# A change to a kernel

A Trainium2 kernel in raw Bass. Each change is traced through the code before it is run; then its result is given, and at the end why.

## The inputs

From the reference program:

~~~python
D_MODEL = 1024
BATCH = 1
SEQ = 256
DEPTH = 2
PLE_DIM = 256
NSA_HEADS = 8
NSA_HEAD_DIM = 64
NSA_GROUPS = 2
NSA_Q_PER_GROUP = NSA_HEADS // NSA_GROUPS
CMP_BLOCK = 32
CMP_STRIDE = 16
CMP_HIDDEN = 4 * NSA_HEAD_DIM
SLC_BLOCK = 64
N_SELECT = 16
WINDOW = 512
Q_BLOCK = 128
RET_HEADS = 4
RET_HEAD_DIM = 128
RET_CHUNK = 128
ROPE_BASE = 10000.0
D_FF = 4 * D_MODEL
EPS = 1e-6
MASK_VALUE = -1e30
FORCE_SCORE = 1e4
NSA_Q_W = NSA_HEADS * NSA_HEAD_DIM
NSA_KV_W = NSA_GROUPS * NSA_HEAD_DIM
NSA_GATE_W = 3 * NSA_HEADS
RET_W = RET_HEADS * RET_HEAD_DIM
IN_SPLITS = (NSA_Q_W, NSA_KV_W, NSA_KV_W, NSA_KV_W, NSA_KV_W, NSA_KV_W, NSA_KV_W, NSA_GATE_W,
             RET_W, RET_W, RET_W, RET_W, D_MODEL, D_MODEL)
D_IN = sum(IN_SPLITS)
HEAD_DIM = 64
MIX_WIDTH = D_MODEL
SB_WIDTH = MIX_WIDTH // 2
SB_HEADS = SB_WIDTH // HEAD_DIM
SSM_WIDTH = MIX_WIDTH - SB_WIDTH
SSM_GROUP = 16
SSM_GROUPS = SSM_WIDTH // SSM_GROUP
SSM_STATE = 64
DSA_HEADS = MIX_WIDTH // HEAD_DIM
def setup_inputs(seed=0):
    out = dict(first_inputs(seed))
    for name, value in second_inputs(seed + 1).items():
        if name != "x":
            out[name + "_2"] = value
    return out
def setup_inputs(seed=0):
    import zlib
    import numpy as np
    out = dict(_drawn_inputs(seed))
    spreads = {}
    factors = {'nsa_q_norm': 3.943,
     'nsa_k_norm': 3.636,
     'cmp_pos_k': 6.391,
     'cmp_pos_v': 2.844,
     'norm_ple': 3.099,
     'ssm_log_dt_2': 45.424,
     'ssm_lam_re_2': 64.0,
     'ssm_lam_im_2': 41.56,
     'ssm_b_re_2': 58.056,
     'ssm_b_im_2': 51.784,
     'ssm_c_re_2': 50.904,
     'ssm_c_im_2': 56.312,
     'ssm_b_glu_2': 53.031}
    for name, (base, spread) in spreads.items():
        noise = np.random.default_rng([zlib.crc32(name.encode()), seed]).standard_normal(out[name].shape)
        drawn = base * np.exp(spread * noise) if base else spread * noise
        out[name] = __import__('jax').numpy.asarray(drawn.astype(out[name].dtype))
    for name, factor in factors.items():
        out[name] = (out[name] * factor).astype(out[name].dtype)
    return out
~~~

## The kernel

This version passes the check below. Parts that the changes do not touch are left out, as marked.

~~~python
from contextlib import ExitStack
import numpy as np
import concourse.bass as bass
from concourse import mybir
F32 = mybir.dt.float32
F32R = mybir.dt.float32r
ALU = mybir.AluOpType
ACT = mybir.ActivationFunctionType
AX_X = mybir.AxisListType.X
P = 128
S = 256
TT = S // P
D = 1024
KT = D // P
DEPTH = 2
DFF = 4 * D
FB = DFF // P
BANK = 512
# ... lines 19 to 25 left out
Z_RQ, Z_RK, Z_RV, Z_RG, Z_MA, Z_MB, D_IN = 1304, 1816, 2328, 2840, 3352, 4376, 5400
N_IN = -(-D_IN // BANK)
# ... lines 28 to 100 left out
TILES = [f"in{c}" for c in range(N_IN)] + ["up_nsa", "up_ret", "out0", "out1"] + _mlp_tiles("")
# ... lines 102 to 116 left out
SPLITS = [f"in{c}" for c in range(N_IN)] + ["out0", "out1"] + _mlp_tiles("") + ["gate0", "gate1"]
SPLITS2 = ["sbo0", "sbo1"] + _mlp_tiles("A.") + ["dso0", "dso1"] + _mlp_tiles("B.")
def _places(splits):
    pairs = (("work", "big"), ("tmp", "rows"))
    late = {"in0": ("work", "zb"), "in1": ("tmp", "rows"), "in2": ("work", "scr"), "in3": ("tmp", "rows"),
            "in4": ("hT", "work"), "in5": ("z0", "big"), "in6": ("scr", "zb"), "in7": ("work", "hT"),
            "in8": ("zb", "scr"), "in9": ("work", "hT"), "in10": ("zb", "hT"),
            "out0": ("work", "zb"), "out1": ("mid", "tmp"),
            "dso0": ("big", "big_a"), "dso1": ("big_b", "work")}
    first = {"ff1.0": ("scr", "z"), "A.ff1.0": ("scr", "z"), "B.ff1.0": ("scr", "b4a")}
    turn = [name for name in splits if name not in late]
    places = {name: late[name] if name in late else pairs[turn.index(name) % 2] for name in splits}
    mixed = {"sbo0": ("b4a", "b4b"), "sbo1": ("tab0", "tab1")}
    places.update((name, first[name]) for name in splits if name in first)
    places.update((name, mixed[name]) for name in splits if name in mixed)
    return places
PLACES, PLACES2 = _places(SPLITS), _places(SPLITS2)
# ... lines 134 to 136 left out
class Signal:
    def __init__(self, sem, per_layer, start=0):
        self.sem, self.per_layer, self.start = sem, per_layer, start
class Where:
    def __init__(self, layer=None):
        self.layer = layer
    def value(self, signal, n):
        if self.layer is None:
            return DEPTH * signal.per_layer + n
        return self.layer * signal.per_layer + n
class Steps:
    def __init__(self, where):
        self.where, self.count, self.last = where, {}, None
    def up(self, signal, by=1):
        self.count[signal] = self.count.get(signal, 0) + by
        self.last = signal
        return signal.sem
    def at(self, signal, n):
        return self.where.value(signal, n)
    def reached(self):
        return self.at(self.last, self.last.start + self.count[self.last])
    def check(self):
        bad = {s.sem.name: (n, s.per_layer) for s, n in self.count.items() if n != s.per_layer}
# ... lines 160 to 162 left out
        self.banks, self.names, self.ready, self.saved, self.at = banks, names, ready, saved, 0
# ... lines 164 to 171 left out
class Kit:
    def __init__(self, mm, tp, next_tile, tile_done, turn_rows, rows_by_tile, units_by_tile, rows_by_split, mlp, finish,
                 turn_token, project, next_split, wait_split, products):
        self.mm, self.tp, self.next_tile, self.tile_done = mm, tp, next_tile, tile_done
        self.turn_rows, self.rows_by_tile, self.units_by_tile = turn_rows, rows_by_tile, units_by_tile
        self.rows_by_split, self.mlp, self.finish = rows_by_split, mlp, finish
# ... lines 178 to 187 left out
def program(nc, ctx, I, out):
# ... lines 189 to 194 left out
    def sig(name, per_layer=0, start=0):
        return Signal(ctx.enter_context(nc.semaphore(name)), per_layer, start)
    ring = [sb(f"ring{i}", [P, SLOT]) for i in range(RING)]
    x = sb("x", [P, TT, D])
    hT = sb("hT", [P, KT, S])
    big = sb("big", [P, TT * D_IN])
# ... lines 201 to 204 left out
    work = sb("work", [P, 10848])
# ... lines 206 to 208 left out
    psum = ctx.enter_context(nc.psum_tensor("psum", [P, 8 * BANK], F32))
    bank = [psum[:, b * BANK:(b + 1) * BANK] for b in range(8)]
# ... lines 211 to 213 left out
    z = big[:, :].rearrange("p (t n) -> p t n", t=TT)
# ... lines 215 to 225 left out
    w_hi = {name: digits(f"w_hi_{name}", buffer, lo, HALF)
            for name, buffer, lo in (("work", "work", FB * S), ("big", "big", FB * S), ("tmp", "tmp", 0),
                                     ("rows", "rows", 0), ("hT", "hT", 0), ("zb", "work", 1536), ("scr", "scr", 0), ("mid", "work", 4096),
                                     ("z", "big", FB * S - HALF), ("z0", "big", 6 * BANK),
                                     ("big_a", "big", HALF), ("big_b", "big", 2 * HALF), ("b4a", "work", 4096),
                                     ("b4b", "work", 4096 + HALF), ("tab0", "big", 0), ("tab1", "big", HALF))}
    w_lo = [digits(f"w_lo{i}", f"ring{i}", 0, SLOT) for i in range(RING)]
    rows_t = rows[:, :].rearrange("p (t n) -> p t n", t=TT)
    gate_t = scr[:, 0:TT * D].rearrange("p (t n) -> p t n", t=TT)
    def part(lo, width, pattern=None, **sizes):
        ap = work[:, lo:lo + width]
        return ap.rearrange(pattern, **sizes) if pattern else ap
# ... lines 238 to 253 left out
    w_ple = big[:, 5392:5392 + 2 * D].rearrange("p (k n) -> p k n", k=2)
# ... lines 255 to 278 left out
    small_in = sig("small_in", 16 * 9)
    late_in = sig("late_in", 16 * 3)
    w1_in, ple_in = sig("w1_in", 16 * len(W1_PARTS)), sig("ple_in", 16)
    small_used = sig("small_used", 1, 1)
    tile_in = [sig(f"tile_in{r}", 16 * len(TILES) // RING) for r in range(RING)]
# ... lines 284 to 290 stand in the diff
    gates_ready = sig("gates_ready", 1)
    gelu_sq, gelu_arg, gelu_gate = sig("gelu_sq", 1), sig("gelu_arg", 1), sig("gelu_gate", 1)
    kc_ready = sig("kc_ready", 1)
    cmp_arg, cmp_exp, cmp_ready = sig("cmp_arg", 1), sig("cmp_exp", 1), sig("cmp_ready", 1)
    scores_ready = sig("scores_ready", 4)
# ... lines 296 to 302 left out
    out_ready, out_saved = sig("out_ready", 4), sig("out_saved", 4)
    ht_split, ht_high = sig("ht_split", 12), sig("ht_high", 4)
    turned, gained = sig("turned", 4), sig("gained", 4)
    ln_mv, x_turned = sig("ln_mv"), sig("x_turned")
    w_hi_ready = sig("w_hi_ready", 2 * len(SPLITS))
    pool_share = sum(name in POOL_SPLITS for name in SPLITS)
# ... lines 309 to 316 stand in the diff
    BATCHES = [(0, 0, 4), (1, 0, 2), (1, 2, 2)]
    def batch_heads(b):
        _, h0, nh = BATCHES[b]
        return [4 * g + h for g in range(GROUPS) for h in range(h0, h0 + nh)]
# ... lines 321 to 323 left out
    def mlp_nth(pre):
        return 1 if pre == "B." else 0
# ... lines 326 to 329 left out
    def pe_kit(pe, st, wide_, aux_, tiles, splits, places):
        tile = {"at": 0, "owed": 0}
# ... lines 332 to 338 left out
        def tp(o, in_, n=P, signal=None):
            ins = pe.transpose(o, in_, ident[0:n, 0:n])
            if signal:
                ins.then_inc(st.up(signal), 1)
            elif tile["owed"]:
                ins.then_inc(st.up(tile_used, tile["owed"]), tile["owed"])
                tile["owed"] = 0
        def next_tile(name, k, m):
            n = tile["at"]
            assert tiles[n] == name
            pe.wait_ge(tile_in[n % RING].sem, st.at(tile_in[n % RING], 16 * (n // RING + 1)))
            tile["at"] += 1
# ... lines 351 to 353 left out
        def turn_rows(names, source, ready=None, counts=(0, 0)):
            for n, name in enumerate(names):
# ... lines 356 to 360 left out
                for k in range(4):
                    lo = (4 * half + k) * P
                    tp(b[:, k * P:(k + 1) * P], source[:, t, lo:lo + P],
                       signal=aux_.ready if k == 3 else None)
        def turn_token(t, half, ready, count):
            pe.wait_ge(ready.sem, st.at(ready, count))
            o = scores[:, (2 * t + half) * BANK:(2 * t + half + 1) * BANK]
            for k in range(4):
                lo = (4 * half + k) * P
                tp(o[:, k * P:(k + 1) * P], x[:, t, lo:lo + P], signal=turned if k == 3 else None)
# ... lines 371 to 398 left out
        def units_by_tile(line, names, w, col=0):
            for n, name in enumerate(names):
                b, nth = line.next(name)
                pe.wait_ge(line.saved.sem, st.at(line.saved, nth))
                for u in range(2):
                    lo = col + (2 * n + u) * P
                    for k in range(KT):
                        mm(b[:, u * S:(u + 1) * S], w[:, k, lo:lo + P], hT[:, k, :], k == 0, k == KT - 1,
                           line.ready if u == 1 and k == KT - 1 else None)
        def wait_split(name, half):
            signal, n = lower_digits(name, splits)
# ... lines 410 to 413 left out
            lo = w_lo[(tile["at"] - 1) % RING][:, 0:k * m].rearrange("p (k n) -> p k n", k=k)
# ... lines 415 to 419 left out
        def rows_by_split(line, names, name, turned=None, counts=(0, 0), m=BANK, between=None, pieces={}):
            lo, hi = next_split(name, KT, m)
            for t, fill in enumerate(names):
# ... lines 423 to 435 left out
                if t == 0 and between:
                    between()
            tile_done()
        def mlp(pre, turns, between=None, second_token=None, between_at=3):
            def ff1_by_token():
                lo, hi = next_split(f"{pre}ff1.0", KT, BANK)
                wait_split(f"{pre}ff1.0", 1)
                for t in range(TT):
                    b, nth = wide_.next(f"{pre}f{t}")
# ... lines 445 to 452 left out
                        products(b, ht_hi[:, k, tok], ht_lo[:, k, tok], hi(k, slice(0, BANK)), lo[:, k, :], k == 0, last,
                                 wide_.ready if last else None)
                tile_done()
            def turn_hidden():
# ... lines 457 to 463 stand in the diff
                lo, hi = next_split(name, KT, BANK)
                o = []
                for q in range(2):
                    b, nth = wide_.next(f"{pre}f{2 * n + q}")
# ... lines 468 to 499 left out
            def ff2(n):
                lo, hi = next_split(f"{pre}ff2.{n}", 4, D)
                wait_split(f"{pre}ff2.{n}", 1)
                pe.wait_ge(hid_lo_ready.sem, st.at(hid_lo_ready, FB // 2 * mlp_nth(pre) + 2 * n + 2))
                for q in range(4):
                    t, c = divmod(q, 2)
                    for k in range(4):
                        last = n == 7 and k == 3
                        if n == 7 and q == between_at and k == 2 and between:
                            between()
# ... lines 510 to 523 left out
        def finish():
            assert tile["at"] == len(tiles) and not tile["owed"]
        return Kit(mm, tp, next_tile, tile_done, turn_rows, rows_by_tile, units_by_tile, rows_by_split, mlp, finish,
                   turn_token, project, next_split, wait_split, products)
    def pe_layer(pe, st):
        wide_, aux_ = wide.again(WIDE), aux.again(AUX)
        kit = pe_kit(pe, st, wide_, aux_, TILES, SPLITS, PLACES)
        mm, tp, next_tile, tile_done = kit.mm, kit.tp, kit.next_tile, kit.tile_done
        turn_rows, rows_by_tile = kit.turn_rows, kit.rows_by_tile
        def chunk(c, between=None, pieces={}):
            kit.rows_by_split(wide_, [f"c{c}t{t}" for t in range(TT)], f"in{c}", ht_split, (2, 4),
                              min(BANK, D_IN - c * BANK), between, pieces)
# ... lines 536 to 546 left out
        def turn_probs(b, n):
# ... lines 548 to 551 left out
            for k in range(4):
                lo = (4 * n + k) * P
                tp(bk[:, k * P:(k + 1) * P], rows[:, lo:lo + P], signal=aux_.ready if k == 3 else None)
# ... lines 555 to 569 left out
        def turn_pair(name, pair):
            b, nth = aux_.next(name)
            pe.wait_ge(aux_.saved.sem, st.at(aux_.saved, nth))
            for n, col in enumerate(pair):
                for t in range(TT):
                    tp(b[:, n * S + t * P:n * S + (t + 1) * P], z[:, t, col:col + P],
# ... lines 576 to 597 left out
        for t in range(TT):
            b, nth = aux_.next(f"q{t}")
            pe.wait_ge(aux_.saved.sem, st.at(aux_.saved, nth))
            for hg in range(4):
                tp(b[:, hg * P:(hg + 1) * P], qn[:, t, hg * P:(hg + 1) * P], signal=aux_.ready if hg == 3 else None)
# ... lines 603 to 623 left out
        def turn_compressed_key():
# ... lines 625 to 628 left out
            tp(b[:, 0:P], kcd.rearrange("p u d -> p (u d)"), signal=aux_.ready)
# ... lines 630 to 637 left out
        def turn_compressed_probs():
# ... lines 639 to 641 left out
            for n in range(4):
                tp(b[:, n * P:(n + 1) * P], pc[:, n // 2, 4 * (n % 2):4 * (n % 2) + 4, :].rearrange("p h n -> p (h n)"),
# ... lines 644 to 648 left out
        def turn_rotated(n):
# ... lines 650 to 654 left out
            for h in range(RH):
                lo = (Z_RQ, Z_RK)[a] + h * RD
                tp(b[:, h * P:(h + 1) * P], z[:, t, lo:lo + RD], signal=aux_.ready if h == 3 else None)
# ... lines 658 to 664 left out
        def turn_p():
            b, nth = aux_.next("pT")
            pe.wait_ge(aux_.saved.sem, st.at(aux_.saved, nth))
            for k in range(2):
                for t in range(TT):
                    tp(b[:, k * S + t * P:k * S + (t + 1) * P], p_sb[:, t, k * P:(k + 1) * P],
                       signal=aux_.ready if k == t == 1 else None)
        def turn_attended(t):
# ... lines 673 to 676 left out
            for k in range(4):
                tp(b[:, k * P:(k + 1) * P], z[:, t, Z_Q + k * P:Z_Q + (k + 1) * P],
# ... lines 679 to 708 left out
        def merge(w, xT, n, first, between=None):
# ... lines 710 to 712 left out
            for k in range(4):
                if between and k == 2:
                    between()
                mm(scores[:, n * BANK:(n + 1) * BANK], xT[:, k, t * P:(t + 1) * P], w[:, k, c * BANK:(c + 1) * BANK],
                   k == 0, k == 3, up_ready if k == 3 else None)
        def turn_mixed(n):
# ... lines 719 to 722 left out
            for k in range(4):
                lo = (4 * c + k) * P
                tp(b[:, k * P:(k + 1) * P], rows_t[:, t, lo:lo + P], signal=aux_.ready if k == 3 else None)
        w = next_tile("up_nsa", 4, D)
        for n in range(4):
            merge(w, yaT, n, 0)
            if n == 1:
                pe.wait_ge(yr_ready.sem, st.at(yr_ready, 1))
                for t in range(TT):
                    b, nth = aux_.next(f"yr{t}")
                    pe.wait_ge(aux_.saved.sem, st.at(aux_.saved, nth))
                    for k in range(4):
                        tp(b[:, k * P:(k + 1) * P], z[:, t, Z_RQ + k * P:Z_RQ + (k + 1) * P],
# ... lines 736 to 738 left out
        w = next_tile("up_ret", 4, D)
# ... lines 740 to 742 left out
        merge(w, yrT, 3, 4, lambda: turn_mixed(1))
        tile_done()
        def turn(t):
            for half in range(2):
# ... lines 747 to 753 stand in the diff
            b, nth = aux_.next(f"np{n}")
            pe.wait_ge(aux_.saved.sem, st.at(aux_.saved, nth))
            for k in range(4):
                lo = (4 * half + k) * P
                tp(b[:, k * P:(k + 1) * P], x[:, t, lo:lo + P], signal=aux_.ready if k == 3 else None)
# ... lines 759 to 765 stand in the diff
        pe.wait_ge(ple_in.sem, st.at(ple_in, 16))
        for c in range(2):
            rows_by_tile(aux_, [f"ple{2 * c + t}" for t in range(TT)], pT, w_ple, 2, c * BANK)
        kit.finish()
    def act_rsqrt(st, act, dst, src, scale, eps, signal=None, power=-0.5):
        act.activation(dst, src, ACT.Ln, bias=eps_col[eps], scale=scale).then_inc(st.up(act_step), 1)
        act.wait_ge(st.last.sem, st.reached())
        act.activation(dst, dst, ACT.Exp, scale=power).then_inc(st.up(signal or act_step), 1)
# ... lines 774 to 777 left out
    def act_norm(st, act, signal=None, power=-0.5, squares=gate_t):
        for t in range(TT):
            act.activation(squares[:, t, :], x[:, t, :], ACT.Square, accum_out=nss[:, t:t + 1]).then_inc(st.up(act_step), 1)
        act.wait_ge(st.last.sem, st.reached())
        act_rsqrt(st, act, nrr, nss, 1.0 / D, EPS, signal, power)
    def act_split(st, act, tiles, splits, name, halves=(0, 1)):
        n = tiles.index(name)
        act.wait_ge(tile_in[n % RING].sem, st.at(tile_in[n % RING], 16 * (n // RING + 1)))
        places, width = PLACES if splits is SPLITS else PLACES2, split_halves(name)
        for h in halves:
            place = places[name][h]
            earlier = [tiles.index(o) for o in splits[:splits.index(name)] if place in places[o]]
            before = [TILES.index(o) - len(TILES) for o in SPLITS if place in PLACES[o]]
# ... lines 791 to 793 left out
            act.activation(w_hi[place][:, 0:width], ring[n % RING][:, h * width:(h + 1) * width], ACT.Copy) \
                .then_inc(st.up(w_hi_ready), 1)
    def lower_digits(name, splits):
        mine = [n for n in splits if (n in POOL_SPLITS) == (name in POOL_SPLITS)]
        return (w_lo_pool if name in POOL_SPLITS else w_lo_ready), mine.index(name)
    def lower_split(st, eng, tiles, splits, name):
        for h in range(2):
            lower_half(st, eng, tiles, splits, name, h)
    def lower_half(st, eng, tiles, splits, name, h):
        n, nth = tiles.index(name), splits.index(name)
        signal, _ = lower_digits(name, splits)
        places, width = PLACES if splits is SPLITS else PLACES2, split_halves(name)
# ... lines 806 to 811 left out
        return (2 * int(num), 2 * int(num) + 1) if kind.endswith("ff1") else ()
    def act_relu(st, act, src, at, tok, signal):
        hi, h = (v[:, at, tok] for v in (hid_hi, hid_f))
        act.activation(h, src, ACT.Relu).then_inc(st.up(signal), 1)
        act.wait_ge(st.last.sem, st.reached())
# ... lines 817 to 830 stand in the diff
            act_relu(st, act, bank[2 + t].rearrange("p (f t) -> p f t", t=P), slice(0, 4), slice(t * P, (t + 1) * P), act_step)
        act_mlp(st, act, wide_, pre, tiles, splits, 1)
    def act_mlp(st, act, wide_, pre, tiles, splits, done=0):
        order = _mlp_tiles(pre)
        for here, ahead in list(zip(order, order[1:]))[done:]:
            if here != f"{pre}ff1.1" or not done:
                act_split(st, act, tiles, splits, ahead)
            for f in hidden_pairs(here):
                b, nth = wide_.next(f"{pre}f{f}")
                act.wait_ge(wide_.ready.sem, st.at(wide_.ready, nth))
                at = hid_slot(2 * f)
                hi, h = (v[:, at:at + 2, :].rearrange("p f t -> p (f t)") for v in (hid_hi, hid_f))
                act.activation(h, b, ACT.Relu).then_inc(st.up(wide_.saved), 1)
                act.wait_ge(st.last.sem, st.reached())
                act.activation(h, h, ACT.Square).then_inc(st.up(act_step), 1)
                act.wait_ge(st.last.sem, st.reached())
                act.activation(hi, h, ACT.Copy).then_inc(st.up(hid_hi_ready), 1)
    def dve_mlp_by_token(st, dve, pre, tiles, splits):
        lower_split(st, dve, tiles, splits, f"{pre}ff1.1")
        lower_split(st, dve, tiles, splits, f"{pre}ff2.0")
        for t in range(TT):
            hi, lo, h = (v[:, 0:4, t * P:(t + 1) * P] for v in (hid_hi, hid_lo, hid_f))
            dve.wait_ge(hid_hi_ready.sem, st.at(hid_hi_ready, FB // 2 * mlp_nth(pre) + t + 1))
            dve.tensor_tensor(lo, h, hi.bitcast(F32), ALU.subtract).then_inc(st.up(hid_lo_ready), 1)
        dve_mlp(st, dve, pre, tiles, splits, 1)
    def dve_mlp(st, dve, pre, tiles, splits, done=0):
        order = _mlp_tiles(pre)
        for here, ahead in list(zip(order, order[1:]))[done:]:
            if here != f"{pre}ff1.1" or not done:
                lower_split(st, dve, tiles, splits, ahead)
            for f in hidden_pairs(here):
                at = hid_slot(2 * f)
                hi, lo, h = (v[:, at:at + 2, :] for v in (hid_hi, hid_lo, hid_f))
                dve.wait_ge(hid_hi_ready.sem, st.at(hid_hi_ready, FB // 2 * mlp_nth(pre) + f + 1))
                dve.tensor_tensor(lo, h, hi.bitcast(F32), ALU.subtract).then_inc(st.up(hid_lo_ready), 1)
    def act_layer(act, st):
        wide_, aux_ = wide.again(WIDE), aux.again(AUX)
        def save_half(c, t):
# ... lines 869 to 871 left out
            act.activation(z[:, t, c * BANK:c * BANK + m], b[:, 0:m], ACT.Copy, scale=nrr[:, t:t + 1]).then_inc(st.up(wide_.saved), 1)
# ... lines 873 to 875 left out
        def exps(b):
# ... lines 877 to 880 left out
            for n in range(2 * nh):
                act.activation(e[:, n, :], view[:, n, :], ACT.Exp, bias=mx[:, n:n + 1],
                                     accum_out=sums[:, n:n + 1]) \
                    .then_inc(st.up(exp_ready if n == 2 * nh - 1 else act_step), 1)
        act.preload_act_table_set("natural_log_exp_and_others")
        act_split(st, act, TILES, SPLITS, "in0")
        act.wait_ge(aux.saved.sem, st.at(aux.saved, 2))
        act_norm(st, act)
        act.wait_ge(st.last.sem, st.reached())
        act_split(st, act, TILES, SPLITS, "in1")
        for c in range(3):
            save_half(c, 0)
            act_split(st, act, TILES, SPLITS, f"in{c + 2}")
# ... lines 894 to 906 left out
        act_split(st, act, TILES, SPLITS, "in5")
        save_chunk(4)
        act_split(st, act, TILES, SPLITS, "in6")
# ... lines 910 to 913 left out
        act.activation(kcs, kv[:, 0:DH], ACT.Square, accum_out=kss).then_inc(st.up(act_step), 1)
# ... lines 915 to 917 left out
        for u in range(2):
            act.activation(kcd[:, u, :], kv[:, 0:DH], ACT.Copy, scale=krr).then_inc(st.up(kc_ready if u else act_step), 1)
        save_half(5, 1)
        act_split(st, act, TILES, SPLITS, "in7")
        save_chunk(6)
        act_split(st, act, TILES, SPLITS, "in8")
# ... lines 924 to 929 left out
        act_split(st, act, TILES, SPLITS, "in9")
# ... lines 931 to 933 left out
        act.activation(z[:, 0, Z_Q:Z_Q + 512], b, ACT.Copy).then_inc(st.up(wide_.saved), 1)
# ... lines 935 to 941 left out
        act_split(st, act, TILES, SPLITS, "in10", (0,))
        save_half(9, 1)
        act_split(st, act, TILES, SPLITS, "in10", (1,))
        b, nth = wide_.next("o1")
        act.wait_ge(wide_.ready.sem, st.at(wide_.ready, nth))
        act.activation(z[:, 1, Z_Q:Z_Q + 512], b, ACT.Copy).then_inc(st.up(wide_.saved), 1)
        for t in range(TT):
            b, nth = wide_.next(f"yr{t}")
            act.wait_ge(wide_.ready.sem, st.at(wide_.ready, nth))
            act.activation(z[:, t, Z_RQ:Z_RQ + 512], b, ACT.Copy).then_inc(st.up(wide_.saved), 1)
# ... lines 952 to 962 left out
        act_split(st, act, TILES, SPLITS, "out0")
        act_split(st, act, TILES, SPLITS, "out1", (0,))
        act.wait_ge(yr_ready.sem, st.at(yr_ready, 1))
        act_split(st, act, TILES, SPLITS, "out1", (1,))
        act_split(st, act, TILES, SPLITS, "ff1.0")
        for n in range(4):
            t, half = divmod(n, 2)
# ... lines 970 to 978 stand in the diff
        act.wait_ge(st.last.sem, st.reached())
        act_split(st, act, TILES, SPLITS, "gate1")
        for n in range(4):
            c, t = divmod(n, 2)
# ... lines 983 to 985 left out
    def dve_layer(dve, st):
        wide_, aux_ = wide.again(WIDE), aux.again(AUX)
# ... lines 988 to 993 left out
        def split_turned(names, gain, first=0):
            for n, name in enumerate(names):
# ... lines 996 to 998 left out
                h, hi, lo = (v[:, 4 * half:4 * half + 4, t * P:(t + 1) * P] for v in (hT, ht_hi, ht_lo))
# ... lines 1000 to 1175 left out
        for n in range(4):
            t, c = divmod(n, 2)
            dve.wait_ge(up_ready.sem, st.at(up_ready, n + 1))
            tt(rows_t[:, t, c * BANK:(c + 1) * BANK], scores[:, n * BANK:(n + 1) * BANK],
# ... lines 1180 to 1186 left out
        def mix(n):
# ... lines 1188 to 1192 left out
            r = rows_t[:, t, c * BANK:(c + 1) * BANK]
# ... lines 1194 to 1211 left out
        def turned_by(n):
            t, half = divmod(n, 2)
            return (v[:, 4 * half:4 * half + 4, t * P:(t + 1) * P] for v in (hT, ht_hi, ht_lo))
# ... lines 1215 to 1224 left out
        for n in range(4):
# ... lines 1226 to 1228 left out
            tt(xv, xv, scores[:, n * BANK:(n + 1) * BANK], ALU.add).then_inc(st.up(out_saved), 1)
            if n == 1:
                lower_split(st, dve, TILES, SPLITS, "ff1.0")
            if n == 2:
                gain(0)
                gain(1)
                low(0)
                low(1)
        gain(2)
# ... lines 1238 to 1244 stand in the diff
            t, c = divmod(n, 2)
            dve.wait_ge(ff2_ready.sem, st.at(ff2_ready, n + 1))
            xv = x[:, t, c * BANK:(c + 1) * BANK]
            dve.scalar_tensor_tensor(out=xv, in0=scores[:, n * BANK:(n + 1) * BANK], scalar=nrr[:, t:t + 1], in1=xv,
# ... lines 1249 to 1251 left out
        lower_split(st, dve, TILES, SPLITS, "gate1")
# ... lines 1253 to 1262 left out
    def pool_layer(pool, st):
        for c in range(7):
            if c == 1:
                pool.wait_ge(ht_split.sem, st.at(ht_split, 4))
            lower_split(st, pool, TILES, SPLITS, f"in{c}")
# ... lines 1268 to 1271 left out
        for a, col in enumerate((Z_RQ, Z_RK)):
            v = z[:, :, col:col + 512].rearrange("p t (h u d) -> p t h u d", u=2, d=64)
            x1, x2 = ([v[:, t, :, u, :] for t in range(TT)] for u in range(2))
            for t in range(TT):
                for n, (xx, tab) in enumerate(((x1, cos), (x2, sin), (x1, sin), (x2, cos))):
                    pool.tensor_tensor(t4[n][:, t], xx[t], tab[:, t], ALU.mult).then_inc(st.up(pool_step), 1)
            pool.wait_ge(st.last.sem, st.reached())
            for t in range(TT):
                pool.tensor_tensor(x1[t], t4[0][:, t], t4[1][:, t], ALU.subtract).then_inc(st.up(pool_step), 1)
                pool.tensor_tensor(x2[t], t4[2][:, t], t4[3][:, t], ALU.add) \
                    .then_inc(st.up(rope_ready if a == t == 1 else pool_step), 1)
            if a == 0:
                lower_split(st, pool, TILES, SPLITS, "in7")
                lower_split(st, pool, TILES, SPLITS, "in8")
                pool.wait_ge(pool_step.sem, st.at(pool_step, st.count[pool_step]))
        for name in [f"in{c}" for c in range(9, N_IN)] + ["out0", "out1"]:
            lower_split(st, pool, TILES, SPLITS, name)
# ... lines 1289 to 1298 left out
    ctab, stab, magtab = (big[:, 1024 * n:1024 * (n + 1)].rearrange("p (j k) -> p j k", k=NCH) for n in range(3))
    cin = big[:, 3072:4096].rearrange("p (r i u n) -> p r i u n", r=2, i=4, u=2)
    kkT = big[:, 3584:4096]
    sv1, sv2 = big[:, 3072:3584], big[:, 3584:4096]
    ca4 = big[:, 4096:8192].rearrange("p (a m) -> p a m", m=P)
    near = big[:, 8192:10240].rearrange("p (j w m) -> p j w m", j=SJ, w=CH)
    bin_ = big[:, 10240:10752].rearrange("p (a c) -> p a c", c=SSM_C)
# ... lines 1306 to 1315 left out
    assert CONST_AT["sin"][1] - ln_lo == 2 * D
    ln_g, ln_b = const[:, ln_lo:ln_lo + D], const[:, ln_lo + D:ln_lo + 2 * D]
# ... lines 1318 to 1323 left out
    yT = hT[:, 4:8, :]
# ... lines 1325 to 1341 left out
    dob = big[:, 0:2048].rearrange("p (t n) -> p t n", t=TT)
# ... lines 1343 to 1348 left out
    zeroed, bd_placed, ca_placed, mag_placed = sig("zeroed"), sig("bd_placed"), sig("ca_placed"), sig("mag_placed")
# ... lines 1350 to 1366 left out
    logit = [rows[:, 0:1024], rows[:, 1024:2048], tmp[:, 0:1024], tmp[:, 1024:2048], big[:, 6144:7168], big[:, 7168:8192]]
    prob = [scr[:, 0:1024], scr[:, 1024:2048], part(6144, 1024), hT[:, 0:4, :].rearrange("p a b -> p (a b)"),
            hT[:, 4:8, :].rearrange("p a b -> p (a b)"), part(6144, 1024)]
# ... lines 1370 to 1386 left out
    def sp_tail(sp):
# ... lines 1388 to 1390 left out
        def load_ln(which, n):
            for dst, v in ((ln_g, "g"), (ln_b, "b")):
                load(dst, I[f"ln_{which}_{v}_2"][n:n + 1, :].broadcast_to([P, D]), ln_in)
# ... lines 1394 to 1407 left out
        sp.wait_ge(ff2_saved.sem, DEPTH * ff2_saved.per_layer)
        load_ln("mix", 0)
        for n, name in enumerate(TILES2):
# ... lines 1411 to 1415 left out
            elif kind.endswith("ff2"):
                s, k, m = I["mlp_w2_2"][layer][int(num) * BANK:(int(num) + 1) * BANK, :], 4, D
# ... lines 1418 to 1438 left out
    def pe_tail(pe, st):
        wide_, aux_ = wide.again(WIDE2), aux.again(AUX2)
        kit = pe_kit(pe, st, wide_, aux_, TILES2, SPLITS2, PLACES2)
        mm, tp, next_tile, tile_done = kit.mm, kit.tp, kit.next_tile, kit.tile_done
# ... lines 1443 to 1571 left out
        kit.wait_split("sbo0", 0)
# ... lines 1573 to 1576 left out
        kit.wait_split("sbo1", 0)
# ... lines 1578 to 1596 left out
        for c in range(2):
            kit.wait_split(f"sbo{c}", 1)
# ... lines 1599 to 1607 left out
        def turn(norm, t):
            for half in range(2):
                kit.turn_token(t, half, ln_done, 4 * (norm - 1) + 2 * t + half + 1)
# ... lines 1611 to 1706 left out
        def project_out(t, ks, group, between=None):
            pe.wait_ge(wide_.saved.sem, st.at(wide_.saved, wide_.nth_save(f"dt{group}")))
            tok = slice(t * P, (t + 1) * P)
            for c in range(2):
                lo, hi = dso[c]
                kit.wait_split(f"dso{c}", ks[0] // 4)
# ... lines 1713 to 1769 left out
    def act_tail(act, st):
        wide_, aux_ = wide.again(WIDE2), aux.again(AUX2)
        norm = [0]
        def save(name, dst, lo=0, hi=BANK, scale=1.0, rows_=slice(0, P), last=True):
            b, nth = wide_.next(name)
            act.wait_ge(wide_.ready.sem, st.at(wide_.ready, nth))
            act.activation(dst, b[rows_, lo:hi], ACT.Copy, scale=scale) \
                .then_inc(st.up(wide_.saved if last else act_step), 1)
# ... lines 1778 to 1791 left out
        for v in (cd0, ca4, near.rearrange("p j w m -> p (j w) m")):
            v = flat(v)
            act.activation(v, zero_col.broadcast_to(list(v.shape)), ACT.Copy).then_inc(st.up(act_step), 1)
        act.wait_ge(sin_arg.sem, st.at(sin_arg, 1))
        act.activation(R[P_SN], R[P_RED], ACT.Sin).then_inc(st.up(act_step), 1)
        act.activation(R[P_CS], R[P_HA], ACT.Sin, bias=half_pi, scale=-1.0).then_inc(st.up(sin_ready), 1)
        act.preload_act_table_set("natural_log_exp_and_others")
        def place(dst, src, signal):
            for u in range(2):
                act.activation(dst(u), src[64 * u:64 * u + 64, :, :], ACT.Copy).then_inc(st.up(signal), 1)
# ... lines 1802 to 1804 left out
        def save_b4(first):
            for place_, n in enumerate(B4_ORDER[first:first + 4]):
                act.wait_ge(b4_turned.sem, st.at(b4_turned, first + place_ + 1))
                act.activation(part(4096 + BANK * n, BANK), bank[4 + place_], ACT.Copy).then_inc(st.up(b4_saved), 1)
        act.wait_ge(aux_.saved.sem, st.at(aux_.saved, aux_.nth_save("ct1")))
        act.wait_ge(act_step.sem, st.at(act_step, st.count[act_step]))
# ... lines 1811 to 1814 left out
        for jl in range(4):
            for i in range(CH):
                act.activation(u4v[32 * i:32 * i + 32, :, jl, :], uv[32 * jl:32 * jl + 32, :, :, i], ACT.Copy) \
                    .then_inc(st.up(u_placed if jl == i == 3 else act_step), 1)
# ... lines 1819 to 1826 left out
        act.activation(magtab[:, :, 1:NCH], bc(R[P_M4], 2, NCH - 1), ACT.Copy).then_inc(st.up(mag_placed), 1)
# ... lines 1828 to 1834 left out
        for w, lo, to, n in shifts:
            act.activation(near[to:to + n, :, w, :], kv[lo:lo + n], ACT.Copy) \
                .then_inc(st.up(act_step if w else wide_.saved), 1)
# ... lines 1838 to 1842 left out
        def softplus_parts(batch):
# ... lines 1844 to 1847 left out
            act.activation(s4, v, ACT.Abs).then_inc(st.up(act_step), 1)
            act.activation(z4, v, ACT.Copy).then_inc(st.up(act_step), 1)
            act.wait_ge(st.last.sem, st.reached())
            act.activation(s4, s4, ACT.Exp, scale=-1.0).then_inc(st.up(act_step), 1)
# ... lines 1852 to 1856 left out
        def save_ao(batch):
            b, nth = wide_.next(f"s{'AB'[batch]}")
            act.wait_ge(wide_.ready.sem, st.at(wide_.ready, nth))
            act.activation(ht_hi[:, 2 * batch:2 * batch + 2, :].rearrange("p k t -> p (k t)"), b, ACT.Copy).then_inc(st.up(act_step), 1)
            act.activation(flat(aoT[:, 2 * batch:2 * batch + 2, :]), b, ACT.Copy).then_inc(st.up(wide_.saved), 1)
# ... lines 1862 to 1881 left out
        def y_place(half):
            act.wait_ge(aux_.saved.sem, st.at(aux_.saved, aux_.nth_save(f"y{half}")))
            for dst, src in y_pieces(half)[0:8]:
                act.activation(dst, src, ACT.Copy).then_inc(st.up(y_placed_act), 1)
# ... lines 1886 to 1894 left out
        for n in range(2):
            b, nth = wide_.next(f"glu{n}")
            act.wait_ge(wide_.ready.sem, st.at(wide_.ready, nth))
            for u in range(2):
# ... lines 1899 to 1902 left out
                act.activation(ge[:, blk * S:(blk + 1) * S], b[:, u * S:(u + 1) * S], ACT.Sigmoid,
                               bias=b_col[:, blk:blk + 1]) \
                    .then_inc(st.up(wide_.saved if u else act_step), 1)
# ... lines 1906 to 1917 left out
        for hl in range(4):
            act.activation(kiz[32 * hl:32 * hl + 32, hl, :], b[0:32, 0:S], ACT.Copy) \
                .then_inc(st.up(kiz_ready if hl == 3 else act_step), 1)
# ... lines 1921 to 1923 left out
        act.activation(wi, bank[2][:, 0:16], ACT.Copy).then_inc(st.up(wide_.saved), 1)
        act.activation(flat(qiT), q, ACT.Copy).then_inc(st.up(wide_.saved), 1)
# ... lines 1926 to 1934 left out
        for f in range(2):
            src = b[64 * f:64 * f + 64, :].rearrange("p (u t) -> p u t", t=S)
            for r in range(2):
                act.activation(dkT[64 * r:64 * r + 64].rearrange("p (u f) t -> p f u t", f=2)[:, f], src, ACT.Copy) \
                    .then_inc(st.up(wide_.saved if f == r == 1 else act_step), 1)
# ... lines 1940 to 1943 left out
        def dsa_exp(g):
# ... lines 1945 to 1947 left out
            for n, h in enumerate(slots(g)):
                act.activation(e[:, n, :], e[:, n, :], ACT.Exp, bias=dmx[:, g, n:n + 1], accum_out=dsums[:, t, h:h + 1]) \
                    .then_inc(st.up(act_step if (n + 1) % (nh // 2) else dexp_ready), 1)
        def save_probs(g):
            act.wait_ge(dpt_ready.sem, st.at(dpt_ready, 2 * g + 2))
            act.activation(prob[g][:, BANK:2 * BANK], bank[3], ACT.Copy).then_inc(st.up(dpt_saved_act), 1)
# ... lines 1954 to 1985 left out
        wide_.at = wide_.names.index("B.f0")
# ... lines 1987 to 1993 left out
    def dve_tail(dve, st):
        wide_, aux_ = wide.again(WIDE2), aux.again(AUX2)
# ... lines 1996 to 2035 left out
        def layer_norm(n, add, between=None, turned_first=None):
# ... lines 2037 to 2281 left out
        dve_mlp_by_token(st, dve, "A.", TILES2, SPLITS2)
# ... lines 2283 to 2285 left out
        def save_x(n):
            t, half = divmod(n, 2)
            dve.wait_ge(turned.sem, st.at(turned, 4 + n + 1))
            copy(hT[:, 4 * half:4 * half + 4, t * P:(t + 1) * P],
# ... lines 2290 to 2338 left out
        def save_probs(g):
            dve.wait_ge(dpt_ready.sem, st.at(dpt_ready, 2 * g + 1))
            copy(prob[g][:, 0:BANK], bank[2]).then_inc(st.up(dpt_saved_dve), 1)
# ... lines 2342 to 2383 left out
            dve.wait_ge(dso_ready.sem, st.at(dso_ready, n + 1))
            xv = x[:, t, c * BANK:(c + 1) * BANK]
            stt(xv, xv, ALPHA, scores[:, n * BANK:(n + 1) * BANK], ALU.mult, ALU.add).then_inc(st.up(dve_step), 1)
        norm_and_split("B.", 3, add_sparse)
# ... lines 2388 to 2394 stand in the diff
        pool.memset(states[:, :, :, 0:1].rearrange("p r j k -> p (r j) k"), 0.0).then_inc(st.up(zeroed), 1)
        pool.wait_ge(masked.sem, st.at(masked, 2))
        for name in ("dso0", "dso1"):
            lower_split(st, pool, TILES2, SPLITS2, name)
    @block.sync
    def _(sp):
        sp.dma_start(x[:, :, :], I["x"][0].rearrange("(t p) n -> p t n", p=P)).then_inc(x_in.sem, 16)
        sp.dma_start(const[:, :], I["const"]).then_inc(const_in.sem, 16)
        for i in range(DEPTH):
# ... lines 2404 to 2408 left out
            sp.wait_ge(small_used.sem, i * small_used.per_layer + 1)
# ... lines 2410 to 2421 left out
            for n, name in enumerate(TILES):
# ... lines 2423 to 2439 left out
                elif name in ("up_nsa", "up_ret"):
                    s, k, m = src("w_" + name), 4, D
                elif kind == "ff1":
                    s, k, m = src("w_ff1")[:, int(num) * BANK:(int(num) + 1) * BANK], KT, BANK
                elif kind == "ff2":
                    s, k, m = src("w_ff2")[int(num) * BANK:(int(num) + 1) * BANK, :], 4, D
# ... lines 2446 to 2453 left out
    def _(pe):
# ... lines 2455 to 2457 left out
        for i in range(DEPTH):
# ... lines 2459 to 2463 left out
    def _(act):
# ... lines 2465 to 2467 left out
        for i in range(DEPTH):
# ... lines 2469 to 2473 left out
    def _(dve):
# ... lines 2475 to 2482 left out
        for i in range(DEPTH):
# ... lines 2484 to 2488 left out
    def _(pool):
        pool.wait_ge(const_in.sem, 16)
        for i in range(DEPTH):
# ... lines 2492 to 2500 left out
def kernel(**inputs):
# ... lines 2502 to 2506 left out
    I = {name[3:]: nc.dram_tensor(name, a.shape, mybir.dt.from_np(a.dtype), kind="ExternalInput").ap()
         for name, a in arrays.items()}
    out = nc.dram_tensor("out", (1, S, D), F32, kind="ExternalOutput").ap()
    build(nc, I, out)
    return run_bass_kernel_spmd(nc, [arrays], core_ids=[0]).results[0]["out"]
~~~

## The check

Each version is built for the chip and then run in the instruction-level simulator with its race detector on. The run must end, and the outputs must be finite and agree with the reference within bounds. A version can fail by a data race, a semaphore race, a deadlock, NaN or inf, wrong values, a read of memory that it has not written, or a refusal by the build. The simulator fills memory that was never written with NaN and refuses most reads of bytes that still belong to an earlier tile.

## Change 1, to the kernel above

~~~diff
--- before.py
+++ after.py
@@ -284,7 +284,7 @@
     tile_used = sig("tile_used", len(TILES))
     wide = Line(bank[0:2], WIDE, sig("wide_ready", len(WIDE)), sig("wide_saved", len(WIDE), 2))
     aux = Line(bank[2:4], AUX, sig("aux_ready", len(AUX)), sig("aux_saved", len(AUX), 2))
-    act_step, dve_step, pool_step = sig("act_step", 62), sig("dve_step", 62), sig("pool_step", 23)
+    act_step, dve_step, pool_step = sig("act_step", 64), sig("dve_step", 62), sig("pool_step", 23)
     norm_ready = sig("norm_ready", 1)
     sq_ready, ss_ready, rr_ready = sig("sq_ready", 1), sig("ss_ready", 1), sig("rr_ready", 1)
     heads_ready = sig("heads_ready", 1)
@@ -309,8 +309,9 @@
     w_lo_ready = sig("w_lo_ready", 2 * (len(SPLITS) - pool_share))
     w_lo_pool = sig("w_lo_pool", 2 * pool_share)
     hid_hi_ready, hid_lo_ready = sig("hid_hi_ready", FB // 2), sig("hid_lo_ready", FB // 2)
-    hid_turned = sig("hid_turned")
-    hid_rows = [hT[:, 2 * t:2 * t + 2, :].rearrange("p k t -> p (k t)") for t in range(TT)]
+    hid_turned = sig("hid_turned", TT)
+    def hid_rows(pre, t):
+        return hT[:, 2 * t:2 * t + 2, :].rearrange("p k t -> p (k t)") if pre else part(4096 + BANK * t, BANK)
     ff2_ready, ff2_saved = sig("ff2_ready", 4), sig("ff2_saved", 4)
     stored = sig("stored")
     zero_set = sig("zero_set")
@@ -457,7 +458,7 @@
                 for t in range(TT):
                     pe.wait_ge(wide_.saved.sem, st.at(wide_.saved, wide_.nth_save(f"{pre}f{t}")))
                     for k in range(4):
-                        tp(bank[2 + t][:, k * P:(k + 1) * P], hid_rows[t][:, k * P:(k + 1) * P],
+                        tp(bank[2 + t][:, k * P:(k + 1) * P], hid_rows(pre, t)[:, k * P:(k + 1) * P],
                            signal=hid_turned if k == 3 else None)
             def ff1(n):
                 name = f"{pre}ff1.{n}"
@@ -747,7 +748,6 @@
                 kit.turn_token(t, half, out_saved, 2 * t + half + 1)
         kit.project(["out0", "out1"], {(0, 1): lambda: turn_mixed(2), (0, 5): lambda: turn_mixed(3), (3, 4): lambda: turn(0)},
                     aux_.saved, (aux_.nth_save("m1"), aux_.nth_save("m3")))
-        turn(1)
         def turn_fed(n):
             t, half = divmod(n, 2)
             pe.wait_ge(ff2_saved.sem, st.at(ff2_saved, 2 * t + 2))
@@ -759,7 +759,7 @@
         def first_token_fed():
             turn_fed(0)
             turn_fed(1)
-        kit.mlp("", 4, first_token_fed, None, 2)
+        kit.mlp("", 4, first_token_fed, lambda: turn(1), 2)
         for c in range(2):
             kit.rows_by_split(wide_, [f"g{2 * c + t}" for t in range(TT)], f"gate{c}", ht_split, (10, 12), BANK, None,
                               {} if c else {(0, 3): lambda: turn_fed(2), (0, 5): lambda: turn_fed(3)})
@@ -817,14 +817,16 @@
         act.activation(h, h, ACT.Square).then_inc(st.up(act_step), 1)
         act.wait_ge(st.last.sem, st.reached())
         act.activation(hi, h, ACT.Copy).then_inc(st.up(hid_hi_ready), 1)
-    def act_mlp_by_token(st, act, wide_, pre, tiles, splits):
+    def act_mlp_by_token(st, act, wide_, pre, tiles, splits, between=None):
         def save_rows(t):
             b, nth = wide_.next(f"{pre}f{t}")
             act.wait_ge(wide_.ready.sem, st.at(wide_.ready, nth))
-            act.activation(hid_rows[t], b, ACT.Copy).then_inc(st.up(wide_.saved), 1)
+            act.activation(hid_rows(pre, t), b, ACT.Copy).then_inc(st.up(wide_.saved), 1)
         save_rows(0)
         act_split(st, act, tiles, splits, f"{pre}ff1.1")
         save_rows(1)
+        if between:
+            between()
         act_split(st, act, tiles, splits, f"{pre}ff2.0")
         for t in range(TT):
             act.wait_ge(hid_turned.sem, st.at(hid_turned, TT * mlp_nth(pre) + t + 1))
@@ -970,9 +972,10 @@
             h, hi = (v[:, 4 * half:4 * half + 4, t * P:(t + 1) * P] for v in (hT, ht_hi))
             act.wait_ge(gained.sem, st.at(gained, n + 1))
             act.activation(hi, h, ACT.Copy).then_inc(st.up(ht_high), 1)
-        act.wait_ge(out_saved.sem, st.at(out_saved, 4))
-        act_norm(st, act, norm_ready, -1.0, rows_t)
-        act_mlp(st, act, wide_, "", TILES, SPLITS)
+        def mlp_norm():
+            act.wait_ge(out_saved.sem, st.at(out_saved, 4))
+            act_norm(st, act, norm_ready, -1.0, big[:, 0:TT * D].rearrange("p (t n) -> p t n", t=TT))
+        act_mlp_by_token(st, act, wide_, "", TILES, SPLITS, mlp_norm)
         act_split(st, act, TILES, SPLITS, "gate0")
         act.wait_ge(ff2_saved.sem, st.at(ff2_saved, 4))
         act_norm(st, act)
@@ -1238,7 +1241,7 @@
         gain(3)
         low(2)
         low(3)
-        dve_mlp(st, dve, "", TILES, SPLITS)
+        dve_mlp_by_token(st, dve, "", TILES, SPLITS)
         lower_split(st, dve, TILES, SPLITS, "gate0")
         dve.wait_ge(norm_ready.sem, st.at(norm_ready, 1))
         for n in range(4):
@@ -2388,7 +2391,7 @@
         dve_mlp_by_token(st, dve, "B.", TILES2, SPLITS2)
         layer_norm(4, lambda t, c: add_mlp(4, t, c))
     def pool_tail(pool, st):
-        pool.wait_ge(hid_hi_ready.sem, (DEPTH - 1) * hid_hi_ready.per_layer + 1)
+        pool.wait_ge(hid_hi_ready.sem, (DEPTH - 1) * hid_hi_ready.per_layer + 2)
         for v in (b4, magtab[:, :, 0:1]):
             pool.memset(v, 0.0).then_inc(st.up(zeroed), 1)
         pool.wait_ge(aux.saved.sem, st.at(aux.saved, 2))
~~~

### Trace

1. Hunks in order.
 - 284: `act_step` per layer goes from 62 to 64.
 - 309: `hid_turned` gains `per_layer` TT = 2. `hid_rows` becomes a function: `hT` for "A."/"B.", `work[4096:5120]` for "".
 - 457: `turn_hidden` reads `hid_rows(pre, t)` into banks 2 and 3.
 - 747 and 759: `turn(1)` leaves its place after `project` and is passed as `second_token`.
 - 817: `act_mlp_by_token` takes `between`, run after `save_rows(1)`.
 - 970: the MLP norm moves into `between`; its squares go from `rows_t` to `big[:, 0:2048]`. ACT uses the by-token form.
 - 1238: DVE uses the by-token form.
 - 2388: the Pool tail's wait on `hid_hi_ready` rises from +1 to +2.

2. Does 64 fit `act_step`? The old `act_mlp` ran 16 pairs with one `act_step` each, the Square: 16. The new path gives each of 2 tokens a Relu (`signal` is `act_step`) and a Square, 4, then pairs f2 to f15 give 14: total 18. The difference is +2, and 62 + 2 = 64. The norm increments as before: two squares and the Ln on `act_step`, the Exp on `norm_ready`. Closed.

3. Other counts. `hid_hi_ready` and `hid_lo_ready`: 2 by token plus 14 pairs = 16 = `FB // 2`. `wide_.saved`: two `save_rows` replace the saves of f0 and f1. `hid_turned`: one increment per token at `k == 3`, 2 per layer. Layer 0 waits 1 and 2; layer 1 waits 3 and 4; the tail starts from DEPTH * 2 = 4 and waits 5, 6 for "A." and 7, 8 for "B." through `TT * mlp_nth(pre) + t + 1`. They agree. DVE's `dve_mlp_by_token` has no `dve_step` increment, and neither had `dve_mlp`, so 62 stands. `w_hi_ready` order stays ff1.0, ff1.1, ff2.0.

4. Can moving `turn(1)` deadlock? The selection inside `mlp` and lines 445-452 are left out; the argument is `second_token`, beside `ff1_by_token`. DVE's sequence: add 0, add 1, `lower_split` of ff1.0, add 2, `gain(0)`, `gain(1)`, `low(0)`, `low(1)`, add 3, then `gain(2)`. PE's token 0 needs split columns of token 0 and the digits of ff1.0; both come before any DVE wait on `turned` 3. `turn(1)` waits `out_saved` 3 and 4, which on PE need only `project`, already issued. ACT's four-step loop waits `gained` 3 and 4, which need `turn(1)`; PE does not need ACT's `save_rows(0)` to get there, since f0 takes one wide bank and f1 the other. No cycle appears if the hook runs before token 1's wait on split columns; that exact place is unseen.

5. `turn(1)` writes banks 6 and 7. Bank 6 waits `out_saved` 3 and bank 7 waits 4, each after DVE's read of that bank. Does ff2 overwrite bank 6 before `gain(2)` read it? `ff2(n)` waits `hid_lo_ready`, which DVE raises after its gains, so no.

6. Tile credits. After `project` the owed `tile_used` went to the first unsignalled transpose of `turn(1)`. Now PE first calls `next_split("ff1.0")`. Could this wait for the owed credit? DVE lowered ff1.0 at n == 1, while the fourth output was still due, so its tile had arrived independently of out1's credit. The ff1.0 matmuls without a signal come before any need of ff1.1, but the body of `mm` is left out; the kit's tail has the same form with `ff1_by_token`, and a later unsignalled transpose in `turn(1)` pays it at the latest. ACT reaches ff1.1 after f0, DVE after the gains, and PE needs neither for `turn(1)`. No cycle.

7. Who else uses `work[4096:5120]`? The digits `mid` sit at `work` 4096, for the first half of out1. ACT's `save_rows(0)` waits f0 ready; PE issues f0 after `project`, and the Trainium skill (TensorE) says matmuls start and complete in program order, so the last `mid` read is over. Any longer-lived data there would already have been destroyed by the out1 digits, which cover the whole range if HALF is 2048. The ff1.0 digits are in `scr` and `big[6144:8192]`, ff1.1's in `tmp` and `rows`, ff2.0's from `work` 8192 and `big` 8192. No overlap.

8. Do the hidden arrays overlap these rows? Token 0's Relu may write slots 0 to 3 while PE still transposes token 1's rows at 4608:5120. The definitions of `hid_hi`, `hid_lo`, `hid_f` are left out. Question left open; the printed lines show no overlap.

9. Write before read: ACT writes rows t, increments `wide_.saved`, and `turn_hidden` waits `nth_save(f"{pre}f{t}")`. Widths are 512 on both sides, four 128-column transposes. ACT then waits `hid_turned` and reads `bank[2 + t]`. Were banks 2 and 3 free? `project` waits `aux_.saved` for m1 and m3. The next aux writer is `np0`, behind `ff2_saved` 2, which DVE raises after it waited `hid_hi_ready`, so ACT's bank reads are complete.

10. Why may the squares leave `rows_t`? `act_split` of ff1.1 now precedes the norm and fills `rows`, so the old target would lose digits. The new target `big[0:2048]` is z of token 0, columns 0 to 2047: Q, keys, values, the NSA gates, Z_RQ, part of Z_RK. The last printed PE reader is the Z_RQ transpose before `up_ret`; DVE's first loop over `up_ready` and its `mix` use the gates from 3352 up. DVE and PE are ordered by `out_saved` 4 and f1 ready. The digits at 3072, 6144 and 8192 and `w_ple` at 5392 are clear of it. If a hidden array lies there, ACT waits for its squares before the Ln, and the Relu comes later. Closed.

11. Is ff1.1's split into `tmp` and `rows` now too early, since the `out_saved` 4 wait moved behind it? ACT's loop has already waited `gained` 4, which DVE raises in `gain(3)` after add 3, and f0 ready covers PE's `turn_mixed` reads. The wait was implied already.

12. Norm values: `nrr` is rewritten before DVE's `norm_ready` wait and after x is final; x changes next only in the ff2 adds, behind that wait. The same reciprocal is applied. ff2.0's split, now before the first hidden blocks, writes from `big` 8192, token 1's columns 2792 to 4839, whose gate reads ended before out1 finished.

13. The Pool tail: the memset of `b4` was released at the first `hid_hi_ready`. With hidden rows in `work`, a region where `save_b4` also works, +1 would leave token 1's rows unread. The new +2 follows the Relu of token 1, which follows `hid_turned` 2 of that layer, when both row blocks have been transposed. `magtab` starts at 2048, clear of the squares. SP's gate for `w_ple`, over the ff1.0 digits, is left out; a wait on any `hid_hi_ready` value is now stronger, since the hidden transposes follow both tokens' products.

14. Weighing: counts agree, buffers printed are disjoint, and the waits chain. The riskiest new access is ACT's write of `work[4096:5120]`, closed by the wait on `wide_.ready` for f0 behind `project`, and on its far side by the Pool wait of +2. What remains is the unseen place of the hidden arrays and of the hook. The forecast is a pass.

Verdict before the run: it passes the check (chance of passing: 86 in 100).

### Result

The version passed the check. It also gave the right result on a Trainium2 chip.

## Why change 1 passed

A near version failed with a data race:

~~~text
RaceCondition: Single-core race (core 0)
WRITE(work) without proper synchronization with prior op READ(work) which is PE instruction #3297, but this WRITE is only synchronized with PE instructions through #3296.
Prior Instruction I-4125 :  PE Matmult wait:S[wide_saved]>=76 out=[dt.float32@psum_set+1536:[[4096, 128], [1, 128]]] in=[dt.float32@const_set:[[3108, 128], [1, 128]], dt.float32@work_set+4608:[[10848, 128], [1, 128]]] start_tensor_calc=True stop_tensor_calc=True is_transpose=True tile_size=(128, 128) tile_position=(0, 0) 
[cut]
~~~

From that version to this one:

~~~diff
--- before.py
+++ after.py
@@ -2392,5 +2392,5 @@
         layer_norm(4, lambda t, c: add_mlp(4, t, c))
     def pool_tail(pool, st):
-        pool.wait_ge(hid_hi_ready.sem, (DEPTH - 1) * hid_hi_ready.per_layer + 1)
+        pool.wait_ge(hid_hi_ready.sem, (DEPTH - 1) * hid_hi_ready.per_layer + 2)
         for v in (b4, magtab[:, :, 0:1]):
             pool.memset(v, 0.0).then_inc(st.up(zeroed), 1)
~~~

The easiest place to break is the far end of the new row buffer's life. In the last layer ACT writes `part(4096 + BANK * t, BANK)`, so token 1's rows are `work[4608:5120]`. PE transposes them into `bank[2 + t]`, and `pool_tail` then clears `b4`.

The near version waited for `hid_hi_ready` at 1 * 16 + 1 = 17. That increment comes from ACT's token 0 Copy, which follows only the first `hid_turned`, raised at `k == 3` of token 0. The message fits. PE is known complete through #3296, likely token 0's last transpose. #3297 is I-4125, reading `work_set+4608` into `psum_set+1536`, bank 3: token 1's first transpose. The write is not named; it is likely Pool's memset of `b4`, whose definition is not printed.

The line that holds is `pool.wait_ge(hid_hi_ready.sem, (DEPTH - 1) * hid_hi_ready.per_layer + 2)`. The value 18 comes after ACT's wait for the layer's second `hid_turned`, so all eight row transposes are complete. The deciding rule comes from the code: one count stands for one token, and both tokens' rows must be read. The message confirms it. With the old `hT` rows and `act_mlp`, no hidden rows lay in `work`, so +1 did not need to cover these reads.

The trace in hindsight. The forecast was right. Step 13 decided it: it traced +1 to "token 1's rows unread" and +2 to both row blocks transposed, just what the near run shows. Recounted: 4 + 14 = 18 `act_step` increments against 16, hence 64; 2 + 14 = 16 for `hid_hi_ready`; `hid_turned` waits 1 to 8. Steps 4, 6 and 8 leaned on left-out lines: the place of `second_token`, the body of `mm`, and the hidden arrays. The simulator pass settles that no deadlock or race was met there, and the chip run gave the right result. Step 7 leaned on an unprinted HALF.

To carry over. When staging rows move into a buffer that a later phase clears, and the producer is split by token, recount which increment of the old gate covers the last token's read, not just the first.
